# A change to a kernel

A Trainium2 kernel in raw Bass. Each change is traced through the code before it is run; then its result is given, and at the end why.

## The inputs

From the reference program:

~~~python
D_MODEL = 1024
BATCH = 1
SEQ = 512
DEPTH = 2
DEC_BATCH = 8
DEC_SEQ = 8
PAST_LEN = 256
PAGE_SIZE = 128
N_A = DEPTH // 2
N_B = DEPTH - N_A
D_INNER = D_MODEL
CONV_W = 31
N_HEADS = 16
HEAD_DIM = 64
KV_HEADS = 4
GROUP = N_HEADS // KV_HEADS
KV_DIM = KV_HEADS * HEAD_DIM
N_BRANCH = 3
L_CMP = 32
CMP_STRIDE = 16
CMP_HID = 256
L_SLC = 64
N_SEL = 16
WINDOW = 512
Q_BLK = 128
NUM_BUCKETS = 32
MAX_DISTANCE = 128
MAX_EXACT = NUM_BUCKETS // 2
Q_WIDTH = N_HEADS * HEAD_DIM
B_IN = Q_WIDTH + N_BRANCH * Q_WIDTH + N_BRANCH * N_HEADS
EPS = 1e-6
NEG = -1e30
BIG = 1e9
kernel_name = 'yoco_conformer_nsa_decode_step'
_drawn_inputs = setup_inputs
def setup_inputs(seed: int = 0) -> dict:
    key = jax.random.key(seed)
    k = jax.random.split(key, 26)
    n_pages = PAST_LEN // PAGE_SIZE
    n_pool = (DEC_BATCH * n_pages * 5) // 4
    w_keep = min(WINDOW, PAST_LEN)
    def nrm(kk, shape, s):
        return jax.random.normal(kk, shape, jnp.float32) * s
    def gain(kk, shape):
        return 1.0 + nrm(kk, shape, 0.05)
    page_table = jax.random.permutation(k[0], n_pool)[:DEC_BATCH * n_pages]
    page_table = page_table.reshape(DEC_BATCH, n_pages).astype(jnp.int32)
    return {
        'x_prompt': nrm(k[1], (BATCH, SEQ, D_MODEL), 1.0),
        'x_sample': nrm(k[2], (DEC_BATCH, DEC_SEQ, D_MODEL), 1.0),
        'state_conv': nrm(k[3], (N_A, DEC_BATCH, CONV_W - 1, D_INNER), 0.5),
        'cache_cmp': nrm(k[4], (n_pool, PAGE_SIZE, 2, KV_HEADS, HEAD_DIM), 1.0),
        'cache_slc': nrm(k[5], (n_pool, PAGE_SIZE, 2, KV_HEADS, HEAD_DIM), 1.0),
        'state_win': nrm(k[6], (DEC_BATCH, w_keep, 2, KV_HEADS, HEAD_DIM), 1.0),
        'page_table': page_table,
        'rel_bias': nrm(k[7], (NUM_BUCKETS, N_HEADS), 0.5),
        'a_norm_pre': gain(k[8], (N_A, D_MODEL)),
        'a_w_in': nrm(k[9], (N_A, D_MODEL, 3 * D_INNER), D_MODEL ** -0.5),
        'a_conv_w': nrm(k[10], (N_A, CONV_W, D_INNER), CONV_W ** -0.5),
        'a_conv_b': nrm(k[11], (N_A, D_INNER), 0.02),
        'a_ln_g': gain(k[12], (N_A, D_INNER)),
        'a_ln_b': nrm(k[13], (N_A, D_INNER), 0.02),
        'a_w_out': nrm(k[14], (N_A, D_INNER, D_MODEL), D_INNER ** -0.5),
        'a_norm_post': gain(k[15], (N_A, D_MODEL)),
        'kv_norm': gain(k[16], (D_MODEL,)),
        'w_kv': nrm(k[17], (D_MODEL, 2 * N_BRANCH * KV_DIM), D_MODEL ** -0.5),
        'cmp_pe': nrm(k[18], (2, L_CMP, HEAD_DIM), 0.1),
        'cmp_w1': nrm(k[19], (2, L_CMP * HEAD_DIM, CMP_HID), (L_CMP * HEAD_DIM) ** -0.5),
        'cmp_w2': nrm(k[20], (2, CMP_HID, HEAD_DIM), CMP_HID ** -0.5),
        'b_norm_pre': gain(k[21], (N_B, D_MODEL)),
        'b_w_in': nrm(k[22], (N_B, D_MODEL, B_IN), D_MODEL ** -0.5),
        'b_w_out': nrm(k[23], (N_B, Q_WIDTH, D_MODEL), Q_WIDTH ** -0.5),
        'b_norm_post': gain(k[24], (N_B, D_MODEL)),
    }
def setup_inputs(seed=0):
    import zlib
    import numpy as np
    out = dict(_drawn_inputs(seed))
    spreads = {}
    factors = {'a_ln_b': 2.758}
    for name, (base, spread) in spreads.items():
        noise = np.random.default_rng([zlib.crc32(name.encode()), seed]).standard_normal(out[name].shape)
        drawn = base * np.exp(spread * noise) if base else spread * noise
        out[name] = __import__('jax').numpy.asarray(drawn.astype(out[name].dtype))
    for name, factor in factors.items():
        out[name] = (out[name] * factor).astype(out[name].dtype)
    return out
~~~

## The kernel

This version passes the check below. Parts that the changes do not touch are left out, as marked.

~~~python
import math
from contextlib import ExitStack
import numpy as np
import concourse.bass as bass
from concourse import mybir
F32 = mybir.dt.float32
F32R = mybir.dt.float32r
I32 = mybir.dt.int32
ALU = mybir.AluOpType
ACT = mybir.ActivationFunctionType
AX = mybir.AxisListType
P = 128
D = 1024
KD = D // P
SEQ = 512
DB, DS = 8, 8
NS = DB * DS
NT = SEQ + NS
# ... lines 19 to 24 stand in the diff
STRIDE = 16
NCP = SEQ // STRIDE - 1
NCS = PAST // STRIDE - 1
KS = PAST + DS
# ... lines 29 to 33 left out
CH = 256
RING = 6
TRING, HRING = 6, 3
# ... lines 37 to 43 left out
def build(nc, I, O):
    ctx = ExitStack()
    with ctx:
        R_RING, R_H, R_C, R_Z, R_F, R_X, R_G = 0, 12288, 16896, 21504, 26112, 32880, 38000
        R_P = R_G + 11880
# ... lines 49 to 51 left out
        page_sb = ctx.enter_context(nc.sbuf_tensor("page_sb", [1, 2 * DB], I32))
# ... lines 53 to 57 left out
        def at(off, *dims, p0=0, p1=P):
            n = int(np.prod(dims))
            v = arena[p0:p1, off:off + n] if off < R_P else kept[p0:p1, off - R_P:off - R_P + n]
            if len(dims) == 1:
                return v
            names = "abcdef"[:len(dims)]
            return v.rearrange(f"p ({' '.join(names)}) -> p {' '.join(names)}",
                               **{c: d for c, d in zip(names[1:], dims[1:])})
        def over(name, off, *dims, dtype=F32R):
            assert off % 8 == 0
            v = nc.alloc_sbuf_tensor_at(name, [P, int(np.prod(dims))], dtype, offset=base + 4 * off)[:, :]
            names = "abcdef"[:len(dims)]
            return v.rearrange(f"p ({' '.join(names)}) -> p {' '.join(names)}",
                               **{c: d for c, d in zip(names[1:], dims[1:])})
        def pb(b, *dims, p0=0, p1=P):
            n = int(np.prod(dims))
            v = psum[p0:p1, b * 512:b * 512 + n]
            if len(dims) == 1:
                return v
            names = "abcdef"[:len(dims)]
            return v.rearrange(f"p ({' '.join(names)}) -> p {' '.join(names)}",
                               **{c: d for c, d in zip(names[1:], dims[1:])})
# ... lines 80 to 86 stand in the diff
        junk_a = at(R_Z, D)
# ... lines 88 to 91 left out
        glu_p = at(R_F, KD, SEQ + W - 1)
        glu_s = at(R_F + KD * (SEQ + W - 1), KD, DB, DS + W - 1)
        conv = at(R_C, KD, NT)
# ... lines 95 to 103 left out
        u_hi = over("u_hi", R_X, KD, NT)
        u_lo = over("u_lo", R_C, KD, NT)
        tile_w = over("tile_whole", R_RING, TRING, KD, P, dtype=F32)
        tile_lo = over("tile_lo", R_RING, TRING, KD, P)
        tile_hi = over("tile_hi", R_RING + TRING * D, HRING, KD, P)
# ... lines 109 to 114 left out
        vecT = at(R_G + 9344, KD, 37)
        ones = at(R_G + 9640, P)
        hid = at(R_G + 9768, 2, 480)
        R_S = R_G + 10728
# ... lines 119 to 123 left out
        wgate_lo = over("wgate_lo", R_S + 760, KD, 48)
        wgate_hi = over("wgate_hi", R_Z + 3200, KD, 48)
# ... lines 126 to 152 left out
        small = [R_P]
        def keep(*dims):
            off = small[0]
            small[0] += int(np.prod(dims))
# ... lines 157 to 159 left out
        late_slots = at(small[0], 2, KV, P)
# ... lines 161 to 166 stand in the diff
        vcbd = keep(2, P)
        pe_sb = keep(2, 16)
        pecol = keep(4)
        ss, ms, sd, rs = (keep(8) for _ in range(4))
# ... lines 171 to 177 left out
        assert small[0] <= 53150, small[0]
        def sem(name):
            return ctx.enter_context(nc.semaphore(name))
# ... lines 181 to 192 stand in the diff
            t_done pt_a pt_d pv_done y_mul y_add
# ... lines 194 to 200 stand in the diff
        tb_in = [sem(f"tb_in{i}") for i in range(2)]
        slot_in = [sem(f"slot_in{i}") for i in range(TRING)]
# ... lines 203 to 207 left out
        def rows_slot(n):
            return rows_ring[:, n % 4] if n % 4 < 2 else late_slots[:, n % 4 - 2]
# ... lines 210 to 213 left out
        def cols(w, c0):
            return [(w[:, c0:c0 + CH].rearrange("(k p) n -> p k n", p=P), None)]
        def tile_cols(w, c0, m):
            c = c0 + ((m // 4) * 8 + m % 4) * HD
# ... lines 218 to 226 stand in the diff
        chunks += [cols(I["w_kv"], c * CH) for c in range(6)]
        C_Q = len(chunks)
        chunks += [tile_cols(b_w, 0, m) for m in range(KD)]
        C_Z = len(chunks)
        chunks += [tile_cols(b_w, D * (1 + br), m) for m in range(KD) for br in range(NBR)]
        C_OB = len(chunks)
        for c in range(4):
            parts = []
            for p in range(2):
                for half in range(2):
                    r = p * 512 + half * 256
                    parts.append((I["b_w_out"][0][r:r + 256, c * CH:(c + 1) * CH].rearrange("(g d) n -> d g n", d=HD),
                                  ("out", p, half)))
            chunks.append(parts)
# ... lines 241 to 248 stand in the diff
            last_use[C_KV + n] = ("kv_mm", kv_at(n, 4) + 1)
        for m in range(KD):
            last_use[C_Q + m] = ("q_mm", m + 1)
        for n in range(NBR * KD):
# ... lines 253 to 260 stand in the diff
                place[c] = (2 * D * i, 2 * D, w_in[i])
        kv_jobs = {kv_at(c, t): (c, t) for c in range(6) for t in range(TT)}
# ... lines 263 to 269 stand in the diff
                    need[name] = max(count, need.get(name, 0))
            need = {k: v for k, v in need.items() if v > waited.get(k, 0)}
            waited.update(need)
            return need.items()
# ... lines 274 to 279 stand in the diff
            if how is None:
                return slot
            _, p, half = how
            return slot[half * HD:half * HD + HD, 4 * p:4 * p + 4, :]
        arrived, totals = {}, {}
# ... lines 285 to 291 left out
        def rows(t):
            return P if t < 4 else NS
# ... lines 294 to 315 left out
        z_at = {9 * m + 3 * i + 1: NBR * m + 2 + i for m in range(KD) for i in range(NBR) if NBR * m + 2 + i < NBR * KD}
# ... lines 317 to 319 left out
        @block.sync
# ... lines 321 to 327 stand in the diff
                sp.dma_start(vec_rows[W + n:W + n + 1], src).then_inc(S["vec_in"], 16)
            def tables(m):
                if m < 2:
                    sp.wait_ge(S["line_out"], 80)
                    sp.wait_ge(S["cp_mm"], 4)
# ... lines 333 to 335 left out
                for half in range(2):
# ... lines 337 to 342 stand in the diff
                    tables(m)
                for name, count in frees(c):
                    sp.wait_ge(S[name], count)
                for src, how in parts:
                    sp.dma_start(chunk_dst(c, how), src).then_inc(place[c][2], 16)
# ... lines 348 to 366 left out
                if c == 11:
                    sp.wait_ge(S["line_out"], 80)
# ... lines 369 to 374 stand in the diff
                if c == C_Q + 5:
                    sp.wait_ge(S["cp_mm"], 2)
                    sp.dma_start(w1_sb, I["cmp_w1"][0].rearrange("(j p) n -> p j n", p=P)).then_inc(S["w1_in"], 16)
            sp.wait_ge(S["z_mm"], 24)
            sp.wait_ge(S["page_in"], 16)
            def past_rows(n):
                b, br = n // 2, n % 2
                for pg in range(2):
                    if br == 0:
                        v = sp.value_load(page_sb[0:1, 2 * b + pg:2 * b + pg + 1], min_val=0, max_val=I["cache_slc"].shape[0] - 1)
                        src = I["cache_slc"].rearrange("g s c k d -> g s (c k d)")[bass.ds(v, 1), :, :].rearrange("a s n -> (a s) n")
                    else:
                        src = I["state_win"][b, pg * P:(pg + 1) * P].rearrange("s c k d -> s (c k d)")
# ... lines 388 to 410 left out
            for n in range(2 * DB):
# ... lines 412 to 415 left out
                new_v_rows(n)
# ... lines 417 to 424 stand in the diff
            pool.wait_ge(S["zeroed"], 1)
            pool.affine_select(out=ident, in_=ident, compare_op=ALU.not_equal, fill=1.0, base=0,
                               pattern=[[-1, P]], channel_multiplier=1).then_inc(S["ident_ready"], 1)
# ... lines 428 to 451 stand in the diff
            for m in range(KD):
                pool.wait_ge(S["lns_ready"], m + 1)
                pool.tensor_tensor(out=zA[:, m], in0=conv[:, m], in1=zA[:, m], op=ALU.mult).then_inc(S["y_ready"], 1)
# ... lines 455 to 475 left out
            for w in range(len(items) + 3):
                if w < len(items):
                    m, br, i, us = items[w]
                    pool.wait_ge(S["den_ready"], w + 1)
                    if br == 0:
# ... lines 481 to 484 left out
                        dst = pc_sb[:, :, 0:64].rearrange("q i (h n) -> q i h n", h=2)[:, :, :, 0:NCP]
                        src = l_sb[:, us[0] % 6, 0:8 * NCP].rearrange("q (i h n) -> q i h n", i=4, h=2)
# ... lines 487 to 508 left out
        def _(act):
            def copy(out, in_, scale=1.0):
                return nc.scalar.activation(out, in_, ACT.Copy, scale=scale)
            for t in range(TT):
                r = rows(t)
# ... lines 514 to 520 stand in the diff
                nc.scalar.activation(sd[0:r, t:t + 1], ms[0:r, t:t + 1], ACT.Sqrt).then_inc(S["sd_a"], 1)
            act.wait_ge(S["early_mm"], 1)
            copy(line[:, 0:SEQ], pb(0, SEQ, p1=H), -1.0).then_inc(S["line_part"], 1)
            act.wait_ge(S["early_mm"], 2)
            copy(pe_sb, pb(1, 2, 16)).then_inc(S["pe_sb_ready"], 1)
            act.wait_ge(S["pe_sb_ready"], 1)
            act.wait_ge(S["zeroes"], ZEROED["slot"])
# ... lines 528 to 533 stand in the diff
                for b in range(4):
                    copy(glu_s[:, 4 * mg:4 * mg + 4, 4 * i + b, 0:W - 1],
                         pb(6 + n % 2, 4, 120)[:, :, b * (W - 1):(b + 1) * (W - 1)]).then_inc(S["state_ready"], 1)
            def ct_copy(n):
                b = n % DB
                act.wait_ge(S["ct_tr"], n + 1)
# ... lines 540 to 548 left out
            for m in range(KD):
# ... lines 550 to 552 left out
                act.wait_ge(S["proj_a"], 3 * m + 2)
                if m >= 2:
                    act.wait_ge(S["glu_ready"], 3 * (m - 1))
# ... lines 556 to 561 stand in the diff
                if m == 7:
                    act.wait_ge(S["kc_mm"], 1)
                    copy(kc_s.rearrange("p b n -> p (b n)"), pb(6, 480)).then_inc(S["kc_ready"], 1)
                act.wait_ge(S["proj_a"], 3 * m + 3)
                if m == 0:
                    act.wait_ge(S["sq_a"], TT)
# ... lines 568 to 574 stand in the diff
                act.wait_ge(S["centred"], m + 1)
# ... lines 576 to 582 stand in the diff
            for m in range(KD):
                act.wait_ge(S["lnx_ready"], m + 1)
                nc.scalar.activation(conv[:, m], conv[:, m], ACT.Silu, scale=vecT[:, m, W + 2:W + 3],
                                     bias=vecT[:, m, W + 3:W + 4]).then_inc(S["lns_ready"], 1)
# ... lines 587 to 626 left out
                copy(tile_hi[:, j % HRING], tile_w[:, j % TRING]).then_inc(S["hi_ready"], 1)
            for n in range(30):
# ... lines 629 to 640 left out
                here = slice(p0, p0 + rows(t))
                act.wait_ge(S["kv_mm"], n + 1)
                src = pb(kv_bank(n), CH)[here]
# ... lines 644 to 776 left out
            for n in range(2 * DB + 5):
# ... lines 778 to 783 left out
                if 1 <= n <= 2 * DB:
# ... lines 785 to 789 left out
                    nc.scalar.activation(L, L, ACT.Exp, scale=-1.0, bias=mn[:, 8 + k % 4:9 + k % 4],
                                         accum_out=den[:, 8 + k % 4:9 + k % 4]).then_inc(S["se_ready"], 1)
# ... lines 792 to 810 left out
        def _(dve):
# ... lines 812 to 814 left out
            def gain(k, r):
                return vecT[:, :, W + k:W + k + 1].broadcast_to([P, KD, r])
# ... lines 817 to 819 left out
            for t in range(TT + 1):
                if t == 1:
                    dve.wait_ge(S["vec_ps"], 1)
                    V.tensor_copy(vecT, pb(2, KD, 37)).then_inc(S["vec_ready"], 1)
                    dve.wait_ge(S["vec_ready"], 1)
                if t < TT:
                    r = rows(t)
                    dve.wait_ge(S["sd_a"], t + 1)
# ... lines 828 to 839 stand in the diff
                dve.wait_ge(S["proj_a"], 3 * m + 2)
                dve.wait_ge(S["sg_ready"], m + 1)
                a, g = pb(0, 1024), sg[:, m % 2]
                V.tensor_tensor(out=glu_p[:, m, W - 1:W - 1 + HT], in0=a[:, 0:HT], in1=g[:, 0:HT], op=ALU.mult).then_inc(S["glu_ready"], 1)
                V.tensor_tensor(out=glu_p[:, m, W - 1 + HT:W - 1 + SEQ], in0=a[:, 512:512 + SEQ - HT], in1=g[:, HT:SEQ],
                                op=ALU.mult).then_inc(S["glu_ready"], 1)
# ... lines 846 to 862 stand in the diff
                V.tensor_copy(bsc[32 * kv:32 * kv + 32, NCS * kv:NCS * (kv + 1)],
# ... lines 864 to 870 stand in the diff
            V.tensor_scalar(rstd_ln.rearrange("p (a n) -> p a n", a=2), halves(2), EPS, None, ALU.add).then_inc(S["eps_ready"], 1)
# ... lines 872 to 881 left out
            for t in range(TT + 1):
                if t < TT:
# ... lines 884 to 887 left out
                    link(dve, V.reciprocal(rs[0:r, 0:1], sd[0:r, 0:1]))
# ... lines 889 to 894 stand in the diff
                    if k == 0:
# ... lines 896 to 901 left out
                if t < TT:
# ... lines 903 to 905 left out
                    link(dve, V.reciprocal(rs[0:r, 1:2], sd[0:r, 1:2]))
                    if t >= 2:
                        dve.wait_ge(S["tr_b"], t - 1)
# ... lines 909 to 915 stand in the diff
                j -= j > KD
                V.tensor_tensor(out=tile_lo[:, j % TRING], in0=tile_w[:, j % TRING], in1=tile_hi[:, j % HRING],
                                op=ALU.subtract).then_inc(S["lo_ready"], 1)
            dve.wait_ge(S["hu_ready"], 2 * TT)
            for m in range(KD):
                dve.wait_ge(S["uh_ready"], m + 1)
                V.tensor_tensor(out=u_lo[:, m], in0=uT[:, m], in1=u_hi[:, m], op=ALU.subtract).then_inc(S["ul_ready"], 1)
# ... lines 923 to 934 left out
                    V.tensor_copy(kt_new[:, br], pb(6 + n % 2, 2, P)[:, :, 0:NS]).then_inc(S["kt_ready"], 1)
# ... lines 936 to 945 left out
            for p in range(2):
                for half in range(2):
                    lo = HD * half
# ... lines 949 to 1060 left out
            def gate_sample(dst, src, br, b):
                for half in range(2):
                    lo = HD * half
# ... lines 1064 to 1073 left out
            def last_rows(t):
                r = rows(t)
                dve.wait_ge(S["sd_a"], TT + t + 1)
                link(dve, V.reciprocal(rs[0:r, t:t + 1], sd[0:r, t:t + 1]))
# ... lines 1078 to 1084 stand in the diff
            dve.wait_ge(S["pv_done"], len(items))
            for half in range(2):
                V.tensor_tensor(out=fold[:, half * NS:half * NS + NS], in0=ident[:, 0:NS], in1=ident[:, NS:P], op=ALU.add).then_inc(S["ones_ready"], 1)
# ... lines 1088 to 1134 left out
            for br in range(2):
                V.tensor_tensor(out=ys, in0=ys, in1=y_br[:, br], op=ALU.add).then_inc(S["y_s"], 1)
                dve.wait_ge(S["y_s"], br + 1)
            dve.wait_ge(S["fo_mm"], TT + 1)
            V.tensor_scalar(ms[:, 4:5], pb(5, 1), 1.0 / D, EPS, ALU.mult, ALU.add).then_inc(S["ms_a"], 1)
# ... lines 1140 to 1146 stand in the diff
                                                 in1=gpost_b[here, half * D // 2:(half + 1) * D // 2], op0=ALU.mult, op1=ALU.mult))
                V.tensor_tensor(out=y_out[here, 0, 0:D // 2], in0=y_out[here, 0, 0:D // 2], in1=x1_back[here, 0, 0:D // 2],
                                op=ALU.add).then_inc(S["fy"], 1)
        @block.tensor
        def _(pe):
# ... lines 1152 to 1156 left out
            def tproduct(b0, lhs, src):
                for k in range(KD):
                    for hf in range(2):
                        ins = pe.matmul(pb(b0 + hf, HT)[0:lhs(k).shape[1]], lhs(k), src[:, k, hf * HT:(hf + 1) * HT],
                                        start=(k == 0), stop=(k == KD - 1))
# ... lines 1162 to 1180 stand in the diff
                pe.wait_ge(S["xn_a_ready"], t + 1)
                if t >= 2:
                    pe.wait_ge(S["h_ready"], t - 1)
# ... lines 1184 to 1208 left out
            def ct_transposes(n):
                pe.wait_ge(rows_in[n % 4], 64 * (n // 4 + 1))
                if n == DB:
                    pe.wait_ge(S["hid_ready"], 2)
                    pe.wait_ge(S["kc_ready"], 1)
                if n >= 2:
                    pe.wait_ge(S["ct_ready"], n - 1)
                else:
                    pe.wait_ge(S["state_ready"], 16)
                for kv in range(KV):
                    ins = pe.transpose(pb(6 + n % 2, KV, P)[:, kv], rows_slot(n)[:, kv], ident)
                ins.then_inc(S["ct_tr"], 1)
            def compress(c, ht, part):
# ... lines 1222 to 1225 left out
                for j in range(8 * part, 8 * part + 8):
                    ins = pe.matmul(pb(6 + ht, 33, NCS), w1_sb[:, j, ht * P:(ht + 1) * P],
# ... lines 1228 to 1245 stand in the diff
                            ct_transposes(n)
                    if j == 1 and 3 <= m < 7:
                        compress(0, (m - 3) // 2, (m - 3) % 2)
                    if j == 1 and m == 7:
# ... lines 1250 to 1264 stand in the diff
            for m in range(KD):
                pe.wait_ge(S["sqd"], m + 1)
# ... lines 1267 to 1273 stand in the diff
                    compress(1, ht, part)
            pe.wait_ge(S["hid_ready"], 4)
            pe.wait_ge(S["z_ready"], KD)
# ... lines 1277 to 1341 left out
                    product(pb(kv_bank(n), CH), ((lhs[:, k], chunk_sb(C_KV + c)[:, k]) for k in range(KD))).then_inc(S["kv_mm"], 1)
# ... lines 1343 to 1379 left out
            for m in range(KD):
                if m >= 3:
                    pe.wait_ge(S["q_ready"], m - 2)
                if m == 1:
                    pe.wait_ge(S["bd_ready"], 4)
# ... lines 1385 to 1391 stand in the diff
            product(pb(0, 124), ((w2_sb[:, 0, ht], hid_p[:, ht]) for ht in range(2))).then_inc(S["cpp_mm"], 1)
# ... lines 1393 to 1400 left out
                tile_product(b0, KD + 1 + n).then_inc(S["z_mm"], 1)
# ... lines 1402 to 1560 left out
    arrays, ins = {}, {}
# ... lines 1562 to 1564 left out
        ins[name] = nc.dram_tensor(f"in_{name}", a.shape, _mybir.dt.from_np(a.dtype), kind="ExternalInput").ap()
# ... lines 1566 to 1572 left out
~~~

## The check

Each version is built for the chip and then run in the instruction-level simulator with its race detector on. The run must end, and the outputs must be finite and agree with the reference within bounds. A version can fail by a data race, a semaphore race, a deadlock, NaN or inf, wrong values, a read of memory that it has not written, or a refusal by the build. The simulator fills memory that was never written with NaN and refuses most reads of bytes that still belong to an earlier tile.

## Change 1, to the kernel above

~~~diff
--- before.py
+++ after.py
@@ -19,6 +19,7 @@
 HT = NT // 2
 TT = 5
 W = 31
+CONV_S = 2 * W - 1
 H, HD, KV, G = 16, 64, 4, 4
 NBR = 3
 PAST, PAGE = 256, 128
@@ -80,7 +81,11 @@
         def halves(b):
             return pb(b, 2, 512)[:, :, 0:HT]
         ring = at(R_RING, RING, KD, CH)
+        x_first = at(R_F, TT, D)
         x_sb = at(R_X, TT, D)
+        h_whole = over("h_whole", R_H, KD, NT, dtype=F32)
+        h_lo = over("h_lo", R_H, KD, NT)
+        h_hi = over("h_hi", R_X, KD, NT)
         hT = at(R_H, KD, NT)
         xn_a = at(R_C, 2, D)
         state_rows = at(R_C + 2 * D, 2, D)
@@ -161,6 +166,7 @@
         vc_s = keep(DB, P)
         bs = keep(KS)
         bsc = keep(4 * NCS)
+        conv_term = at(small[0], 2, DB, DS)
         kt_new = keep(2, 2, NS)
         kcbd = keep(2, 64)
         fold = at(small[0], P)
@@ -181,12 +187,12 @@
         S = {n: sem(n) for n in """
             zeroed ident_ready ones_ready zeroes vec_in vec_ps vec_ready state_in bias_in early_mm line_part line_out
             sq_a ms_a sd_a xn_a_ready tr_a h_ready state_tr state_ready
-            proj_a sg_ready glu_ready z_ready conv_step
+            proj_a sg_ready glu_ready z_ready conv_step conv_s
             page_in w1_in pe_in pe_sb_ready pe_ready w2_in ct_tr ct_ready cs_mm pe_col hid_ready kc_mm kc_ready vc_mm vc_ready
             centred sqd stat_mm eps_ready std_ready lnx_ready lns_ready y_ready
             co_tr co_ready co_out new_packed late
             o_mm gpost_in sq_b ms_b sd_b o_scaled x1_ready sq_c ms_c sd_c xn_b_ready tr_b hu_ready x1_out
-            kv_mm kv_ready uh_ready ul_ready hi_ready lo_ready kt_tr kt_ready ctp_tr ctp_ready kv_out cp_mm hidp_ready cpp_mm bd_ready
+            kv_mm kv_ready uh_ready ul_ready hi_ready lo_ready lo_pool hh_ready hl_ready kt_tr kt_ready ctp_tr ctp_ready kv_out cp_mm hidp_ready cpp_mm bd_ready
             q_mm q_ready wg_in gate_mm gate_ready gate_tr gR_ready gate_out gS_in qbd_ready
             z_mm zb_ready silu_ready bs_in bsc_ready
             e2_ready s_done l_ready cmin_ready exp_done den_ready pn_ready
@@ -194,7 +200,7 @@
             skt_tr skt_ready kts_new ss_mm sl_ready se_ready sp_ready st_tr pts_ready so_mm or_ready ot_tr ys_mul y_s
             fo_mm fy
             """.split()}
-        ZEROED = {"pad": 1, "slot": 2, "blocks": 4, "bias": 5, "keys": 9, "probs": 10, "table": 11, "queries": 12}
+        ZEROED = {"slot": 1, "blocks": 3, "bias": 4, "pad": 5, "keys": 9, "probs": 10, "table": 11, "queries": 12}
         w_in = [sem(f"w_in{i}") for i in range(RING)]
         x_in = [sem(f"x_in{i}") for i in range(TT)]
         rows_in = [sem(f"rows_in{i}") for i in range(4)]
@@ -218,9 +224,7 @@
             return [(w[:, c + half * 256:c + half * 256 + HD].rearrange("(k p) n -> p k n", p=P), half * HD) for half in range(2)]
         a_w = I["a_w_in"][0]
         b_w = I["b_w_in"][0]
-        chunks = []
-        for c in range(4):
-            chunks += [cols(a_w, c * CH), cols(a_w, D + c * CH), cols(a_w, 2 * D + c * CH)]
+        chunks = [[(a_w[:, n * D + m * P:n * D + (m + 1) * P].rearrange("(k p) n -> p k n", p=P), 0)] for m in range(KD) for n in range(3)]
         C_OA = len(chunks)
         chunks += [cols(I["a_w_out"][0], c * CH) for c in range(4)]
         C_KV = len(chunks)
@@ -241,8 +245,8 @@
         def kv_at(c, t):
             return 10 * (c // 2) + (4 * (c % 2) + t if t < 4 else 8 + c % 2)
         last_use = {}
-        for n in range(12):
-            last_use[n] = ("proj_a", 3 * (2 * (n // 3) + 1) + n % 3 + 1)
+        for n in range(C_OA):
+            last_use[n] = ("proj_a", n + 1)
         for n in range(4):
             last_use[C_OA + n] = ("o_mm", TT)
         for n in range(6):
@@ -253,8 +257,8 @@
             last_use[C_Z + n] = ("z_mm", n + 1)
         place = {}
         for c in range(len(chunks)):
-            if C_Q <= c < C_OB:
-                i = (c - C_Q) % TRING
+            if C_Q <= c < C_OB or c < C_OA:
+                i = (c - C_Q if c >= C_Q else c) % TRING
                 place[c] = (D * i, D, slot_in[i])
             else:
                 i = (4, 5, 3, 0, 1, 2)[c - C_KV] if C_KV <= c < C_Q else c % RING if c < C_KV else c - C_OB
@@ -263,7 +267,9 @@
         waited = {}
         def frees(c):
             lo, n, _ = place[c]
-            need = {"z_mm": NBR * KD} if c == C_OB + 3 else {}
+            need = {}
+            if lo < (TRING + HRING) * D and TRING * D < lo + n:
+                need = {"z_mm": NBR * KD} if c >= C_OB else {"proj_a": C_OA}
             for b in range(c):
                 if place[b][0] < lo + n and lo < place[b][0] + place[b][1]:
                     name, count = last_use[b]
@@ -274,6 +280,8 @@
         def chunk_sb(c):
             return ring[:, place[c][0] // (2 * D)]
         def chunk_dst(c, how):
+            if c < C_OA:
+                return tile_w[:, c % TRING]
             if C_Q <= c < C_OB:
                 return tile_w[:, (c - C_Q) % TRING, :, how:how + HD]
             slot = chunk_sb(c)
@@ -321,7 +329,7 @@
         def _(sp):
             for t in range(TT):
                 src = I["x_prompt"][0, t * P:(t + 1) * P, :] if t < 4 else I["x_sample"].rearrange("b t d -> (b t) d")
-                sp.dma_start(x_sb[0:rows(t), t], src).then_inc(x_in[t], 16)
+                sp.dma_start(x_first[0:rows(t), t], src).then_inc(x_in[t], 16)
             sp.dma_start(vec_rows[0:W], I["a_conv_w"][0]).then_inc(S["vec_in"], 16)
             for n, name in enumerate(("a_norm_pre", "a_conv_b", "a_ln_g", "a_ln_b", "kv_norm", "b_norm_pre")):
                 src = I[name].rearrange("(a n) -> a n", a=1) if name == "kv_norm" else I[name]
@@ -337,6 +345,18 @@
                     h = 8 * (m // 4) + 4 * half + m % 4
                     src = bass.AP(bias_copies.tensor, h * P * NX + P - 1, [[NX - 1, P], [1, SEQ]])
                     sp.dma_start(tb[:, m % 2, half], src).then_inc(tb_in[m % 2], 16)
+            cache = I["cache_cmp"].rearrange("g (s a) c k d -> g s a c k d", a=2)
+            def past_cmp(n):
+                c, b = n // DB, n % DB
+                if n >= 4:
+                    sp.wait_ge(S["ct_tr"], n - 3)
+                for pg in range(2):
+                    v = sp.value_load(page_sb[0:1, 2 * b + pg:2 * b + pg + 1], min_val=0, max_val=I["cache_cmp"].shape[0] - 1)
+                    for par in range(2):
+                        src = cache[bass.ds(v, 1), :, par, c, :, :]
+                        sp.dma_start(rows_slot(n)[pg * 64:pg * 64 + 64, :, par * HD:(par + 1) * HD],
+                                     src.rearrange("g s k d -> (g s) k d")).then_inc(rows_in[n % 4], 16)
+            past_cmp_at = {3: range(4), 7: range(4, 7), 10: range(7, 10), 13: range(10, 12)}
             tables_at = {C_Z + 6: (0, 1), C_Z + 12: (2,), C_Z + 15: (3,), C_Z + 18: (4,), C_Z + 21: (5,), C_OB: (6, 7)}
             for c, parts in enumerate(chunks):
                 for m in tables_at.get(c, ()):
@@ -369,6 +389,17 @@
                     sp.dma_start(bs, bass.AP(bias_copies.tensor, SEQ - 1 - PAST, [[P * NX, H], [NX - 1, DS], [1, KS]])).then_inc(S["bs_in"], 16)
                 if c == 2:
                     sp.dma_start(w1_sb, I["cmp_w1"][0].rearrange("(j p) n -> p j n", p=P)).then_inc(S["w1_in"], 16)
+                if c in past_cmp_at:
+                    sp.wait_ge(S["page_in"], 16)
+                    for n in past_cmp_at[c]:
+                        past_cmp(n)
+                if c == C_OA:
+                    for n in range(12, 16):
+                        past_cmp(n)
+                    sp.wait_ge(S["proj_a"], C_OA)
+                    for t in range(TT):
+                        src = I["x_prompt"][0, t * P:(t + 1) * P, :] if t < 4 else I["x_sample"].rearrange("b t d -> (b t) d")
+                        sp.dma_start(x_sb[0:rows(t), t], src).then_inc(x_in[t], 16)
                 if c == C_OA + 1:
                     sp.wait_ge(S["cs_mm"], 2)
                     sp.dma_start(w1_sb, I["cmp_w1"][1].rearrange("(j p) n -> p j n", p=P)).then_inc(S["w1_in"], 16)
@@ -417,8 +448,8 @@
                 if n in (8, 12):
                     x1_rows(n // 4)
             x1_rows(4)
-            sp.wait_ge(x_in[0], 16 * 5)
-            sp.wait_ge(x_in[1], 16 * 3)
+            sp.wait_ge(x_in[0], 16 * 6)
+            sp.wait_ge(x_in[1], 16 * 4)
         @block.gpsimd
         def _(pool):
             pool.memset(ident, 0.0).then_inc(S["zeroed"], 1)
@@ -428,24 +459,39 @@
             pool.dma_start(page_sb[:, :], I["page_table"].rearrange("b (g a) -> a (b g)", a=1)).then_inc(S["page_in"], 16)
             pool.memset(line[:, SEQ:NX], BIG).then_inc(S["line_part"], 1)
             pool.memset(ones, 1.0 / D).then_inc(S["ones_ready"], 1)
-            pool.memset(glu_p[:, :, 0:W - 1], 0.0).then_inc(S["zeroes"], 1)
             pool.memset(ctS[:, :, 32, :], 0.0).then_inc(S["zeroes"], 1)
             pool.memset(kcbd, 0.0).then_inc(S["zeroes"], 1)
             pool.memset(vcbd, 0.0).then_inc(S["zeroes"], 1)
             pool.memset(bsc, BIG).then_inc(S["zeroes"], 1)
-            pool.wait_ge(S["page_in"], 16)
-            cache = I["cache_cmp"].rearrange("g (s a) c k d -> g s a c k d", a=2)
-            for c in range(2):
-                for b in range(DB):
-                    n = DB * c + b
-                    if n >= 4:
-                        pool.wait_ge(S["ct_tr"], n - 3)
-                    for pg in range(2):
-                        v = pool.value_load(page_sb[0:1, 2 * b + pg:2 * b + pg + 1], min_val=0, max_val=I["cache_cmp"].shape[0] - 1)
-                        for par in range(2):
-                            src = cache[bass.ds(v, 1), :, par, c, :, :]
-                            pool.dma_start(rows_slot(n)[pg * 64:pg * 64 + 64, :, par * HD:(par + 1) * HD],
-                                           src.rearrange("g s k d -> (g s) k d")).then_inc(rows_in[n % 4], 16)
+            pool.wait_ge(S["xn_a_ready"], TT)
+            pool.memset(glu_p[:, :, 0:W - 1], 0.0).then_inc(S["zeroes"], 1)
+            def split_lo_a(j):
+                pool.wait_ge(S["hi_ready"], j + 1)
+                pool.tensor_tensor(out=tile_lo[:, j % TRING], in0=tile_w[:, j % TRING], in1=tile_hi[:, j % HRING],
+                                   op=ALU.subtract).then_inc(S["lo_pool"], 1)
+            split_lo_a(1)
+            split_lo_a(2)
+            for m in range(KD):
+                if m + 1 < KD:
+                    split_lo_a(3 * m + 4)
+                pool.wait_ge(S["glu_ready"], 3 * (m + 1))
+                pool.wait_ge(S["vec_ready"], 1)
+                pool.wait_ge(S["state_ready"], 16)
+                dst = conv[:, m, SEQ:NT].rearrange("p (b t) -> p b t", b=DB)
+                before = CONV_S * m
+                pool.tensor_scalar(dst, glu_s[:, m, :, 0:DS], vecT[:, m, 0:1], vecT[:, m, W + 1:W + 2],
+                                   ALU.mult, ALU.add).then_inc(S["conv_s"], 1)
+                for w in range(1, W + 1):
+                    if w < W:
+                        if m > 0 or w > 2:
+                            pool.wait_ge(S["conv_s"], before + 2 * w - 2)
+                        pool.tensor_scalar(conv_term[:, w % 2], glu_s[:, m, :, w:w + DS], vecT[:, m, w:w + 1], None,
+                                           ALU.mult).then_inc(S["conv_s"], 1)
+                    if w > 1:
+                        pool.wait_ge(S["conv_s"], before + 2 * w - 2)
+                        pool.tensor_tensor(out=dst, in0=dst, in1=conv_term[:, (w - 1) % 2], op=ALU.add).then_inc(S["conv_s"], 1)
+                if m + 1 < KD:
+                    split_lo_a(3 * m + 5)
             pool.dma_start(O["conv_sample"][0, :, 0:W - 1 - DS, :], I["state_conv"][0, :, DS:W - 1, :]).then_inc(S["late"], 16)
             pool.dma_start(O["win_sample"][:, 0:PAST], I["state_win"]).then_inc(S["late"], 16)
             pool.wait_ge(S["z_ready"], KD)
@@ -514,7 +560,7 @@
                 act.wait_ge(x_in[t], 16)
                 if t:
                     act.wait_ge(S["sq_a"], t)
-                nc.scalar.activation(junk_a[0:r], x_sb[0:r, t], ACT.Square, accum_out=ss[0:r, t:t + 1]).then_inc(S["sq_a"], 1)
+                nc.scalar.activation(junk_a[0:r], x_first[0:r, t], ACT.Square, accum_out=ss[0:r, t:t + 1]).then_inc(S["sq_a"], 1)
             for t in range(TT):
                 r = rows(t)
                 act.wait_ge(S["ms_a"], t + 1)
@@ -528,6 +574,18 @@
             def pe_slot(c):
                 copy(ctS[:, :, 32, 0:2].rearrange("p j c -> p c j"), pe_sb[:, c].rearrange("p (c j) -> p c j", c=2)).then_inc(S["pe_ready"], 1)
             pe_slot(0)
+            for t in range(TT):
+                act.wait_ge(S["h_ready"], t + 1)
+                here = slice(t * P, t * P + rows(t))
+                copy(h_hi[:, :, here], h_whole[:, :, here]).then_inc(S["hh_ready"], 1)
+            def split_hi_a(j):
+                act.wait_ge(slot_in[j % TRING], arrived[j])
+                if j >= HRING:
+                    act.wait_ge(S["proj_a"], j - HRING + 1)
+                copy(tile_hi[:, j % HRING], tile_w[:, j % TRING]).then_inc(S["hi_ready"], 1)
+            for j in range(HRING):
+                split_hi_a(j)
+            act.wait_ge(S["xn_a_ready"], TT)
             for n in range(4):
                 i, mg = n // 2, n % 2
                 act.wait_ge(S["state_tr"], n + 1)
@@ -556,6 +614,9 @@
                 else:
                     act.wait_ge(S["vec_ps"], 1)
                 nc.scalar.activation(sg[:, m % 2].rearrange("p (a n) -> p a n", a=2), halves(2), ACT.Sigmoid).then_inc(S["sg_ready"], 1)
+                if m + 1 < KD:
+                    split_hi_a(3 * m + 3)
+                    split_hi_a(3 * m + 4)
                 if m < 3:
                     for n in range(3 * m, min(3 * m + 3, DB)):
                         ct_copy(n)
@@ -568,7 +629,9 @@
                 if m == 3:
                     act.wait_ge(S["line_out"], 16)
                 nc.scalar.activation(zA[:, m].rearrange("p (a n) -> p a n", a=2), halves(4), ACT.Silu).then_inc(S["z_ready"], 1)
-            for b in range(6):
+                if m + 1 < KD:
+                    split_hi_a(3 * m + 5)
+            for b in range(4):
                 ct_copy(DB + b)
             act.wait_ge(S["glu_ready"], 3 * KD)
             for m in range(KD):
@@ -576,7 +639,7 @@
                 if m >= 2:
                     act.wait_ge(S["stat_mm"], m)
                 nc.scalar.activation(sg[:, m % 2], conv[:, m], ACT.Square).then_inc(S["sqd"], 1)
-            for b in range(6, DB):
+            for b in range(4, DB):
                 ct_copy(DB + b)
             act.wait_ge(S["eps_ready"], 1)
             nc.scalar.activation(rstd_ln, rstd_ln, ACT.Sqrt).then_inc(S["std_ready"], 1)
@@ -828,12 +891,21 @@
                     link(dve, V.reciprocal(rs[0:r, t:t + 1], sd[0:r, t:t + 1]))
                     if t >= 2:
                         dve.wait_ge(S["tr_a"], t - 1)
-                    V.tensor_scalar(xn_a[0:r, t % 2], x_sb[0:r, t], rs[0:r, t:t + 1], None, ALU.mult).then_inc(S["xn_a_ready"], 1)
+                    V.tensor_scalar(xn_a[0:r, t % 2], x_first[0:r, t], rs[0:r, t:t + 1], None, ALU.mult).then_inc(S["xn_a_ready"], 1)
                 if t:
                     k, r = t - 1, rows(t - 1)
                     dve.wait_ge(S["tr_a"], k + 1)
-                    V.tensor_tensor(out=hT[:, :, k * P:k * P + r], in0=pb(4 + 2 * (k % 2), KD, P)[:, :, 0:r], in1=gain(0, r),
+                    V.tensor_tensor(out=h_whole[:, :, k * P:k * P + r], in0=pb(4 + 2 * (k % 2), KD, P)[:, :, 0:r], in1=gain(0, r),
                                     op=ALU.mult).then_inc(S["h_ready"], 1)
+            for t in range(TT):
+                dve.wait_ge(S["hh_ready"], t + 1)
+                here = slice(t * P, t * P + rows(t))
+                V.tensor_tensor(out=h_lo[:, :, here], in0=h_whole[:, :, here], in1=h_hi[:, :, here], op=ALU.subtract).then_inc(S["hl_ready"], 1)
+            def split_lo_a(j):
+                dve.wait_ge(S["hi_ready"], j + 1)
+                V.tensor_tensor(out=tile_lo[:, j % TRING], in0=tile_w[:, j % TRING], in1=tile_hi[:, j % HRING],
+                                op=ALU.subtract).then_inc(S["lo_ready"], 1)
+            split_lo_a(0)
             dve.wait_ge(S["zeroes"], ZEROED["pad"])
             dve.wait_ge(S["state_ready"], 16)
             for m in range(KD):
@@ -846,17 +918,18 @@
                 V.tensor_tensor(out=glu_s[:, m, :, W - 1:W - 1 + DS],
                                 in0=a[:, 512 + SEQ - HT:512 + HT].rearrange("p (b t) -> p b t", b=DB),
                                 in1=g[:, SEQ:NT].rearrange("p (b t) -> p b t", b=DB), op=ALU.mult).then_inc(S["glu_ready"], 1)
+                if m + 1 < KD:
+                    split_lo_a(3 * m + 3)
                 dve.wait_ge(S["glu_ready"], 3 * (m + 1))
                 for w in range(W):
                     tap = vecT[:, m, w:w + 1]
-                    for part, (src, dst) in enumerate(((glu_p[:, m, w:w + SEQ], conv[:, m, 0:SEQ]),
-                                                       (glu_s[:, m, :, w:w + DS], conv[:, m, SEQ:NT].rearrange("p (b t) -> p b t", b=DB)))):
-                        if w == 0:
-                            ins = V.tensor_scalar(dst, src, tap, vecT[:, m, W + 1:W + 2], ALU.mult, ALU.add)
-                        else:
-                            dve.wait_ge(S["conv_step"], 2 * W * m + 2 * (w - 1) + part + 1)
-                            ins = V.scalar_tensor_tensor(out=dst, in0=src, scalar=tap, in1=dst, op0=ALU.mult, op1=ALU.add)
-                        ins.then_inc(S["conv_step"], 1)
+                    src, dst = glu_p[:, m, w:w + SEQ], conv[:, m, 0:SEQ]
+                    if w == 0:
+                        ins = V.tensor_scalar(dst, src, tap, vecT[:, m, W + 1:W + 2], ALU.mult, ALU.add)
+                    else:
+                        dve.wait_ge(S["conv_step"], W * m + w)
+                        ins = V.scalar_tensor_tensor(out=dst, in0=src, scalar=tap, in1=dst, op0=ALU.mult, op1=ALU.add)
+                    ins.then_inc(S["conv_step"], 1)
             dve.wait_ge(S["bs_in"], 16)
             dve.wait_ge(S["zeroes"], ZEROED["bias"])
             for kv in range(KV):
@@ -864,7 +937,8 @@
                               bs[32 * kv:32 * kv + 32, 31:31 + 16 * (NCS - 1) + 1:16]).then_inc(S["bsc_ready"], 1)
             dve.wait_ge(S["stat_mm"], 1)
             for m in range(KD):
-                dve.wait_ge(S["conv_step"], 2 * W * (m + 1))
+                dve.wait_ge(S["conv_step"], W * (m + 1))
+                dve.wait_ge(S["conv_s"], CONV_S * (m + 1))
                 V.tensor_tensor(out=conv[:, m].rearrange("p (a n) -> p a n", a=2), in0=conv[:, m].rearrange("p (a n) -> p a n", a=2),
                                 in1=halves(0), op=ALU.subtract).then_inc(S["centred"], 1)
             dve.wait_ge(S["stat_mm"], 1 + KD)
@@ -889,6 +963,7 @@
                     V.scalar_tensor_tensor(out=scaled_b[0:r], in0=pb(2 * (t % 2), D, p1=r), scalar=rs[0:r, 0:1],
                                            in1=gpost_a[0:r], op0=ALU.mult, op1=ALU.mult).then_inc(S["o_scaled"], 1)
                     dve.wait_ge(S["o_scaled"], t + 1)
+                    dve.wait_ge(x_in[t], 32)
                     V.tensor_tensor(out=x_sb[0:r, t], in0=x_sb[0:r, t], in1=scaled_b[0:r], op=ALU.add).then_inc(S["x1_ready"], 1)
                 if t:
                     k, rk = t - 1, rows(t - 1)
@@ -909,7 +984,7 @@
                     dve.wait_ge(S["x1_ready"], t + 1)
                     V.tensor_scalar(xn_b[0:r, t % 2], x_sb[0:r, t], rs[0:r, 1:2], None, ALU.mult).then_inc(S["xn_b_ready"], 1)
             def split_lo(j):
-                dve.wait_ge(S["hi_ready"], j + 1)
+                dve.wait_ge(S["hi_ready"], C_OA + j + 1)
                 if j == KD:
                     V.tensor_tensor(out=wgate_lo, in0=wgate, in1=wgate_hi, op=ALU.subtract).then_inc(S["lo_ready"], 1)
                     return
@@ -1078,7 +1153,7 @@
                 if t >= 2:
                     dve.wait_ge(fy_out[t % 2], 16 * (t // 2))
                 dve.wait_ge(S["gpost_in"], 32)
-                dve.wait_ge(x_in[t % 2], 16 * (t // 2 + 2))
+                dve.wait_ge(x_in[t % 2], 16 * (t // 2 + 3))
                 link(dve, V.scalar_tensor_tensor(out=y_out[0:r, t % 2], in0=pb(4 + 2 * (t % 2), D, p1=r), scalar=rs[0:r, t:t + 1],
                                                  in1=gpost_b[0:r], op0=ALU.mult, op1=ALU.mult))
                 V.tensor_tensor(out=y_out[0:r, t % 2], in0=y_out[0:r, t % 2], in1=x1_back[0:r, t % 2], op=ALU.add).then_inc(S["fy"], 1)
@@ -1140,7 +1215,7 @@
             dve.wait_ge(S["sd_a"], 2 * TT)
             link(dve, V.reciprocal(rs[:, 4:5], sd[:, 4:5]))
             dve.wait_ge(fy_out[0], 16 * 2)
-            dve.wait_ge(x_in[0], 16 * 5)
+            dve.wait_ge(x_in[0], 16 * 6)
             for half in range(2):
                 here = slice(half * NS, half * NS + NS)
                 link(dve, V.scalar_tensor_tensor(out=y_out[here, 0, 0:D // 2], in0=pb(4, D // 2)[here], scalar=rs[here, 4:5],
@@ -1162,19 +1237,19 @@
                 return ins
             def await_chunk(c):
                 pe.wait_ge(place[c][2], arrived[c])
-            def split_product(b0, j, w_hi, w_lo):
-                pe.wait_ge(S["lo_ready"], j + 1)
+            def split_product(b0, w_hi, w_lo, x_hi=u_hi, x_lo=u_lo):
                 for k in range(KD):
                     for hf in range(2):
                         out = pb(b0 + hf, HT)[0:w_hi.shape[2]]
-                        h, l = (x[:, k, hf * HT:(hf + 1) * HT] for x in (u_hi, u_lo))
+                        h, l = (x[:, k, hf * HT:(hf + 1) * HT] for x in (x_hi, x_lo))
                         pe.matmul(out, w_hi[:, k], h, start=(k == 0), stop=False)
                         pe.matmul(out, w_hi[:, k], l, start=False, stop=False)
                         ins = pe.matmul(out, w_lo[:, k], h, start=False, stop=(k == KD - 1))
                 return ins
             def tile_product(b0, j):
                 c = j - (j > KD)
-                return split_product(b0, j, tile_hi[:, c % HRING], tile_lo[:, c % TRING])
+                pe.wait_ge(S["lo_ready"], KD + j + 1)
+                return split_product(b0, tile_hi[:, c % HRING], tile_lo[:, c % TRING])
             pe.wait_ge(S["ident_ready"], 1)
             for t in range(TT):
                 r = rows(t)
@@ -1228,18 +1303,20 @@
                                     ctS[:, j % 8, :, j // 8:j // 8 + NCS], start=(j == 0), stop=(j == 15))
                 if part:
                     ins.then_inc(S["cs_mm"], 1)
-            pe.wait_ge(S["h_ready"], TT)
+            pe.wait_ge(S["hl_ready"], TT)
             pe.wait_ge(S["line_part"], 2)
             pe.wait_ge(S["pe_sb_ready"], 1)
             pe.wait_ge(S["vec_ready"], 1)
             for m in range(KD):
                 for j in range(3):
-                    c = 3 * (m // 2) + j
-                    await_chunk(c)
+                    if j == 0:
+                        pe.wait_ge(S["lo_ready"], m + 1)
+                    else:
+                        pe.wait_ge(S["lo_pool"], 2 * m + j)
                     if m:
                         pe.wait_ge(*((S["glu_ready"], 3 * m), (S["sg_ready"], m), (S["z_ready"], m))[j])
-                    lo = (m % 2) * P
-                    ins = tproduct(2 * j, lambda k: chunk_sb(c)[:, k, lo:lo + P], hT)
+                    c = 3 * m + j
+                    ins = split_product(2 * j, tile_hi[:, c % HRING], tile_lo[:, c % TRING], h_hi, h_lo)
                     ins.then_inc(S["proj_a"], 1)
                     if j == 1 and m < 3:
                         for n in range(3 * m, min(3 * m + 3, DB)):
@@ -1250,15 +1327,13 @@
                         pe.wait_ge(S["w2_in"], 16 * 8)
                         pe.wait_ge(S["hid_ready"], 2)
                         product(pb(6, 480), ((w2_sb[:, 0, ht], hid[:, ht]) for ht in range(2))).then_inc(S["kc_mm"], 1)
-            for b in range(3):
+            for b in range(4):
                 ct_transposes(DB + b)
             pe.wait_ge(S["ones_ready"], 1)
             pe.wait_ge(S["glu_ready"], 3 * KD)
             for m in range(KD):
-                if m == KD - 1:
-                    for b in range(3, 6):
-                        ct_transposes(DB + b)
-                pe.wait_ge(S["conv_step"], 2 * W * (m + 1))
+                pe.wait_ge(S["conv_step"], W * (m + 1))
+                pe.wait_ge(S["conv_s"], CONV_S * (m + 1))
                 for hf in range(2):
                     ins = pe.matmul(pb(hf, HT), ones, conv[:, m, hf * HT:(hf + 1) * HT], start=(m == 0), stop=(m == KD - 1))
             ins.then_inc(S["stat_mm"], 1)
@@ -1267,7 +1342,7 @@
                 for hf in range(2):
                     ins = pe.matmul(pb(2 + hf, HT), ones, sg[:, m % 2, hf * HT:(hf + 1) * HT], start=(m == 0), stop=(m == KD - 1))
                 ins.then_inc(S["stat_mm"], 1)
-            for b in range(6, DB):
+            for b in range(4, DB):
                 ct_transposes(DB + b)
             for ht in range(2):
                 for part in range(2):
@@ -1385,7 +1460,8 @@
                 if m == 2:
                     pe.wait_ge(S["hidp_ready"], 2)
                 tile_product(2 * (m % 3), m).then_inc(S["q_mm"], 1)
-            split_product(6, KD, wgate_hi, wgate_lo).then_inc(S["gate_mm"], 1)
+            pe.wait_ge(S["lo_ready"], 2 * KD + 1)
+            split_product(6, wgate_hi, wgate_lo).then_inc(S["gate_mm"], 1)
             pe.wait_ge(S["q_ready"], 7)
             compress_p(1, 0)
             pe.wait_ge(S["hidp_ready"], 4)
~~~

### Trace

1. Hunks in order.
- Constants, views: `CONV_S` = 61; `x_first` at R_F, `h_whole`/`h_lo` at R_H, `h_hi` at R_X, `conv_term` at the offset of `kt_new`.
- Semaphores `conv_s`, `lo_pool`, `hh_ready`, `hl_ready`; `ZEROED` renumbered.
- `chunks`: 24 A tiles of 128 columns in `tile_w`, on `slot_in`; `last_use`, `place`, `frees`, `chunk_dst` follow.
- SP: x into `x_first`, `past_cmp` moved from Pool, x reloaded into `x_sb`, `x_in` totals raised.
- Pool: pad memset moved, `split_lo_a`, sample convolution.
- ACT: h and weight hi parts; compressed-row copies grouped 4+4.
- DVE: h lo parts, every third weight lo part, prompt convolution only, later `hi_ready` and `x_in` counts.
- PE: `split_product` for the A projections, `lo_ready` offset by KD, waits on `conv_s`.

2. Space. `x_first` covers 26112 to 31232. `glu_p` covers 26112 to 30448, `glu_s` 30448 to 32880, so `x_first` shares bytes with both. `h_hi` covers 32880 to 37488, inside `x_sb`'s 32880 to 38000. Both `over` offsets are multiples of 8. `conv_term` takes 2*8*8 = 128 words under `kt_new`'s 256, and `small` does not grow.

3. Can a glu write hit x still being read? Pool's pad memset follows `pool.wait_ge(S["xn_a_ready"], TT)`. ACT's state copies follow the same wait. Each `xn_a_ready` comes after that tile's `sd_a`, which comes after its Square on ACT. DVE's glu writes follow `state_ready` 16. Every overwrite is therefore ordered.

4. `ZEROED`. Pool now increments for ctS (1), kcbd (2), vcbd (3), bsc (4), glu pad (5). The table says slot 1, blocks 3, bias 4, pad 5. ACT waits only for slot before `pe_slot`, which does not need the late pad, so no cycle arises there.

5. Split of h. ACT waits `h_ready` t+1, writes `h_hi`; DVE waits `hh_ready` t+1, writes `h_lo` over `h_whole` elementwise, same positions. PE waits `hl_ready` TT = 5. ACT now stands on `h_ready` 5 before its state copies: does PE need a state copy before its last h transpose? Lines 1184 to 1208 are left out; the printed t loop waits only on `xn_a_ready` and `h_ready`. Nothing shown makes a cycle.

6. Weight rings. Tile j is in `tile_w[j % 6]`, its hi part in `tile_hi[j % 3]`. Refill c=6 finds b=0 with ("proj_a", 1). Hi part j=3 waits `proj_a` 1; product 0 had waited for lo part 0, so the reader of `tile_hi[0]` has finished. j=23 waits `proj_a` 21. Each slot receives its next increment only after the old tile's product, so `arrived[j]` is not met by two DMAs mixed.

7. lo counts. DVE does j = 0, 3, ..., 21: 8 increments. Pool does 1, 2, 4, 5, ..., 22, 23: 16. PE for m waits `lo_ready` m+1, `lo_pool` 2m+1 and 2m+2: m=0 gives 1, 1, 2; m=3 gives 4, 7, 8; m=7 gives 8, 15, 16. These match in order. Later `tile_product` waits KD + j + 1, the gate waits 2*KD + 1 = 17, and DVE's `split_lo` waits 24 + j + 1 after 24 A increments of `hi_ready`. Consistent.

8. Does the loop lock up? At m=0 ACT, after the sigmoid, makes hi parts 3 and 4, needing `proj_a` 1 and 2, already given. Pool makes lo 4, waits `glu_ready` 3, convolves, makes lo 5, which needs `proj_a` 3 through ACT. PE's m=1, j=2 product waits for that convolution, whose inputs come from m=0. m=7 adds no new tile. There is no cycle.

9. The A ring against later chunks. c=24 takes words 0 to 2048, slots 0 and 1: b=18, 19 give `proj_a` 20. c=27 takes 6144 to 8192, in `tile_hi`: it needs `proj_a` 24, already waited for at c=26. c=28 with i=4 starts at 8192, below 9216: the same condition needs 24. c=C_OB+3 still needs `z_mm` 24, already waited for at c=C_OB.

10. `past_cmp` on SP. n=0..3 go after chunk 3 without a `ct_tr` wait. After c=7 (`proj_a` 2) n=4, 5, 6 wait `ct_tr` 1, 2, 3, which m=0, j=1 gives; transpose 2 needs `ct_ready` 1, and ACT reaches `ct_copy(0)` once chunks 3 and 4 have landed, already issued. After c=10 (`proj_a` 5) n=7, 8, 9 wait 4, 5, 6, from m=1. After c=13 (`proj_a` 8) n=10, 11 wait 7, 8, from m=2. At C_OA n=12..15 wait 9..12, from PE's `for b in range(4)`. Transpose 11 needs `ct_ready` 10, supplied by ACT's own group of four. Transposes 12 to 15 come after the squares on both engines. Every wait is met.

11. `c == 11` still waits `line_out` 80, now in the middle of the A chunks. Its issuer is left out; ACT already needs `line_out` 16 at m=3, and nothing printed ties that output to later projections. The dynamic DMA form matches SP's own `past_rows`. More `value_load` calls land on SP, 32 beside the 16 for pages; whether registers suffice, the Trainium skill does not say.

12. Sample convolution on Pool. Increments for one m: initial #1, term 1 #2, term 2 #3, add 1 #4, term 3 #5, add 2 #6. Add w-1 waits 2w-2: at w=2, 2 (initial and term 1); at w=3, 4 (term 2 and add 1); at w=31, 60 (term 30 is #59, add 29 #60). Term 3 reuses buffer 1 after 4, when add 1 has read it. The last is 61 = `CONV_S`. For m>0, term 1 waits `before`, all earlier work. Back-to-back dependent Pool instructions wait on completion, which the Trainium skill's GPSIMD engine page requires only across cores but which suffices here too.

13. Operands. Pool touches `conv`, `glu_s`, `vecT`, tiles: all SBUF, no PSUM. DVE writes `conv[:, m, 0:SEQ]`, Pool `SEQ:NT`, disjoint. Pool's first write into R_C, over `xn_a` and `state_rows`, follows `glu_ready` 3 and `state_ready` 16, so PE has read both. DVE's own chain waits `W * m + w`: 1 at m=0, w=1; 248 at the end. The mean matmul and the centring wait both counters.

14. PSUM. `split_product(2 * j, ...)` writes banks 0 to 5 as `tproduct` did, under the same `glu_ready`, `sg_ready`, `z_ready` waits. `start` is set only on the first of the three products at k=0, per bank. By the skill's PSUM page that clears bits once per bank, so the rest accumulate.

15. x reload. SP waits `proj_a` 24, so `h_hi` is no longer read, then writes `x_sb`; DVE waits `x_in[t]` 32 before adding. Later counts: `x_in[0]` 16*3, 16*4, 16*5, then 16*6; `x_in[1]` 16*3, 16*4. SP's final waits 96 and 64 agree.

16. Weighing. No fault follows from printed lines. The riskiest new access is the reload of `x_sb` over `h_hi`, closed by `sp.wait_ge(S["proj_a"], C_OA)`. What remains is in unseen parts: PE's state transposes, numeric `c` conditions, and registers on SP. The forecast is that the version should pass.

Verdict before the run: it passes the check (chance of passing: 77 in 100).

### Result

The version passed the check.

## Why change 1 passed

A near version was refused by the build:

~~~text
ValueError: I-893: Engine Pool is invalid for TensorScalarPtr instruction. Must be DVE. A scalar_tensor_tensor runs only on the Vector engine (DVE), and the compiler refuses the program. Use nc.vector.scalar_tensor_tensor
  line 1644, in kernel: build(nc, ins, outs)
  line 433, in build: @block.gpsimd
  line 486, in _: ins = pool.scalar_tensor_tensor(out=dst, in0=glu_s[:, m, :, w:w + DS], scalar=tap, in1=dst, op0=ALU.mult, op1=ALU.add)
~~~

From that version to this one (the hunks that bear on the fault; 7 others are left out):

~~~diff
--- before.py
+++ after.py
@@ -20,4 +20,5 @@
 TT = 5
 W = 31
+CONV_S = 2 * W - 1
 H, HD, KV, G = 16, 64, 4, 4
 NBR = 3
@@ -166,4 +167,5 @@
         bs = keep(KS)
         bsc = keep(4 * NCS)
+        conv_term = at(small[0], 2, DB, DS)
         kt_new = keep(2, 2, NS)
         kcbd = keep(2, 64)
@@ -478,12 +479,16 @@
                 pool.wait_ge(S["state_ready"], 16)
                 dst = conv[:, m, SEQ:NT].rearrange("p (b t) -> p b t", b=DB)
-                for w in range(W):
-                    tap = vecT[:, m, w:w + 1]
-                    if w == 0:
-                        ins = pool.tensor_scalar(dst, glu_s[:, m, :, w:w + DS], tap, vecT[:, m, W + 1:W + 2], ALU.mult, ALU.add)
-                    else:
-                        pool.wait_ge(S["conv_s"], W * m + w)
-                        ins = pool.scalar_tensor_tensor(out=dst, in0=glu_s[:, m, :, w:w + DS], scalar=tap, in1=dst, op0=ALU.mult, op1=ALU.add)
-                    ins.then_inc(S["conv_s"], 1)
+                before = CONV_S * m
+                pool.tensor_scalar(dst, glu_s[:, m, :, 0:DS], vecT[:, m, 0:1], vecT[:, m, W + 1:W + 2],
+                                   ALU.mult, ALU.add).then_inc(S["conv_s"], 1)
+                for w in range(1, W + 1):
+                    if w < W:
+                        if m > 0 or w > 2:
+                            pool.wait_ge(S["conv_s"], before + 2 * w - 2)
+                        pool.tensor_scalar(conv_term[:, w % 2], glu_s[:, m, :, w:w + DS], vecT[:, m, w:w + 1], None,
+                                           ALU.mult).then_inc(S["conv_s"], 1)
+                    if w > 1:
+                        pool.wait_ge(S["conv_s"], before + 2 * w - 2)
+                        pool.tensor_tensor(out=dst, in0=dst, in1=conv_term[:, (w - 1) % 2], op=ALU.add).then_inc(S["conv_s"], 1)
                 if m + 1 < KD:
                     split_lo_a(3 * m + 5)
@@ -934,5 +939,5 @@
             for m in range(KD):
                 dve.wait_ge(S["conv_step"], W * (m + 1))
-                dve.wait_ge(S["conv_s"], W * (m + 1))
+                dve.wait_ge(S["conv_s"], CONV_S * (m + 1))
                 V.tensor_tensor(out=conv[:, m].rearrange("p (a n) -> p a n", a=2), in0=conv[:, m].rearrange("p (a n) -> p a n", a=2),
                                 in1=halves(0), op=ALU.subtract).then_inc(S["centred"], 1)
@@ -1323,14 +1328,11 @@
                         pe.wait_ge(S["hid_ready"], 2)
                         product(pb(6, 480), ((w2_sb[:, 0, ht], hid[:, ht]) for ht in range(2))).then_inc(S["kc_mm"], 1)
-            for b in range(3):
+            for b in range(4):
                 ct_transposes(DB + b)
             pe.wait_ge(S["ones_ready"], 1)
             pe.wait_ge(S["glu_ready"], 3 * KD)
             for m in range(KD):
-                if m == KD - 1:
-                    for b in range(3, 6):
-                        ct_transposes(DB + b)
                 pe.wait_ge(S["conv_step"], W * (m + 1))
-                pe.wait_ge(S["conv_s"], W * (m + 1))
+                pe.wait_ge(S["conv_s"], CONV_S * (m + 1))
                 for hf in range(2):
                     ins = pe.matmul(pb(hf, HT), ones, conv[:, m, hf * HT:(hf + 1) * HT], start=(m == 0), stop=(m == KD - 1))
~~~

The easiest place to break was the sample convolution moved to Pool. The near version wrote each tap after the first as `pool.scalar_tensor_tensor(...)`, and the build refused it: such an instruction "runs only on the Vector engine (DVE)". That rule comes from the message.

This version splits each of those taps. `pool.tensor_scalar(conv_term[:, w % 2], ...)` forms the product and `pool.tensor_tensor(out=dst, in0=dst, in1=conv_term[:, (w - 1) % 2], op=ALU.add)` adds it. The build accepts both, including the `[P, 1]` tap operands.

The split needs a buffer and a new count. `conv_term` has two halves of 64 words. It takes 128 words at the start of `kt_new`'s 256, which is written only later. Each channel block gives 1 + 30 + 30 = 61 increments, which is `CONV_S = 2 * W - 1`. `pool.wait_ge(S["conv_s"], before + 2 * w - 2)` puts term w-1 before its add. It also puts add w-2 before both the next add and the reuse of its half. For w = 31 it waits for 60: term 30 is the 59th increment and add 29 the 60th. DVE and PE wait for `CONV_S * (m + 1)`, so they read complete sums.

The fused form still stands on DVE in the prompt convolution, the engine the message demands.

On a chip. No chip run of this version is shown, and a pass in the simulator leaves that open.

The trace in hindsight. The forecast was right. Step 12 decided it: the order of the split convolution and its 61 increments recount correctly. Step 13 named the operands as SBUF, but it tested only memory. It never asked whether Pool may run `tensor_scalar` and `tensor_tensor`, the kind of point on which the near version was refused. Step 16 ranked the `x_sb` reload first; that risk is real and closed, but it is not the one the near run shows.

One number in step 13 is false: the last wait in DVE's own chain, `W * m + w` at m=7, w=30, is 247. The count of 248 is the final total, which the mean matmul and the centring wait for through `W * (m + 1)`. The slip does not touch the verdict.

Steps 5 and 11 rested on left-out lines: the state transposes on PE, and the issuer of `line_out`. Step 16 adds the numeric `c` conditions. The pass settles these doubts for the simulator, and the SP registers for the build.

To carry over. When a fused multiply-add moves from DVE to Pool, check that the build allows that instruction on Pool, not only that its operands are in SBUF. If it is split in two, recount the increments and every wait on them.
